# A change to a kernel

A Trainium2 kernel in Tile. Each change is traced through the code before it is run; then its result is given, and at the end why.

## The inputs

From the reference program:

~~~python
D_MODEL = 1024
BATCH = 1
SEQ = 1024
DEPTH = 1
CHUNK = 64
Q_BLOCK = 128
GMLP_BLOCK = 128
A_GROUPS = 4
A_GDIM = 64
A_WIDTH = A_GROUPS * A_GDIM
B_HEADS = 4
B_QK_DIM = 64
B_V_DIM = 2 * B_QK_DIM
B_WIDTH = B_HEADS * B_V_DIM
C_HEADS = 4
C_HEAD_DIM = 64
C_WIDTH = C_HEADS * C_HEAD_DIM
IDX_HEADS = 8
IDX_DIM = 32
TOPK_MAX = 256
MIX_WIDTH = A_WIDTH + B_WIDTH + C_WIDTH
FFN_HIDDEN = -(-8 * D_MODEL // (3 * 256)) * 256
OFF_A_U = 0
OFF_A_V = OFF_A_U + A_WIDTH
OFF_B_Q = OFF_A_V + A_WIDTH
OFF_B_K = OFF_B_Q + B_HEADS * 2 * B_QK_DIM
OFF_B_V = OFF_B_K + B_HEADS * 2 * B_QK_DIM
OFF_C_Q = OFF_B_V + B_WIDTH
OFF_C_K = OFF_C_Q + C_WIDTH
OFF_C_V = OFF_C_K + C_WIDTH
OFF_I_Q = OFF_C_V + C_WIDTH
OFF_I_K = OFF_I_Q + IDX_HEADS * IDX_DIM
OFF_I_W = OFF_I_K + IDX_DIM
IN_WIDTH = OFF_I_W + IDX_HEADS
DEEPNORM_ALPHA = (2 * DEPTH) ** 0.25
DEEPNORM_BETA = (8 * DEPTH) ** -0.25
LN_EPS = 1e-5
kernel_name = 'hybrid_gmlp_diffattn_dsa_deepnorm'
_drawn_inputs = setup_inputs
def setup_inputs(seed: int = 0) -> dict:
    key = jax.random.key(seed)
    ks = jax.random.split(key, 20)
    f32 = jnp.float32
    nrm = lambda k, shape: jax.random.normal(k, shape, dtype=f32)
    return {
        'x': nrm(ks[0], (BATCH, SEQ, D_MODEL)),
        'w_in': nrm(ks[1], (DEPTH, D_MODEL, IN_WIDTH)) * D_MODEL ** -0.5,
        'gmlp_w_s': nrm(ks[2], (DEPTH, A_GROUPS, GMLP_BLOCK, GMLP_BLOCK)) * GMLP_BLOCK ** -0.5,
        'gmlp_b_s': 1.0 + 0.1 * nrm(ks[3], (DEPTH, A_GROUPS, GMLP_BLOCK)),
        'gmlp_ln_g': 1.0 + 0.05 * nrm(ks[4], (DEPTH, A_GROUPS, A_GDIM)),
        'gmlp_ln_b': 0.02 * nrm(ks[5], (DEPTH, A_GROUPS, A_GDIM)),
        'lam_q1': 0.1 * nrm(ks[6], (DEPTH, B_QK_DIM)),
        'lam_k1': 0.1 * nrm(ks[7], (DEPTH, B_QK_DIM)),
        'lam_q2': 0.1 * nrm(ks[8], (DEPTH, B_QK_DIM)),
        'lam_k2': 0.1 * nrm(ks[9], (DEPTH, B_QK_DIM)),
        'diff_subln_g': 1.0 + 0.05 * nrm(ks[10], (DEPTH, B_V_DIM)),
        'w_out': nrm(ks[11], (DEPTH, MIX_WIDTH, D_MODEL)) * MIX_WIDTH ** -0.5 * DEEPNORM_BETA,
        'ln1_g': 1.0 + 0.05 * nrm(ks[12], (DEPTH, D_MODEL)),
        'ln1_b': 0.02 * nrm(ks[13], (DEPTH, D_MODEL)),
        'w_gu': nrm(ks[14], (DEPTH, D_MODEL, 2 * FFN_HIDDEN)) * D_MODEL ** -0.5,
        'w_down': nrm(ks[15], (DEPTH, FFN_HIDDEN, D_MODEL)) * FFN_HIDDEN ** -0.5 * DEEPNORM_BETA,
        'ln2_g': 1.0 + 0.05 * nrm(ks[16], (DEPTH, D_MODEL)),
        'ln2_b': 0.02 * nrm(ks[17], (DEPTH, D_MODEL)),
    }
def setup_inputs(seed=0):
    import zlib
    import numpy as np
    out = dict(_drawn_inputs(seed))
    spreads = {}
    factors = {'gmlp_b_s': 3.781,
     'gmlp_ln_g': 8.0,
     'gmlp_ln_b': 37.243,
     'lam_q1': 200.0,
     'lam_k1': 2.678,
     'lam_k2': 200.0,
     'diff_subln_g': 3.55,
     'ln2_b': 2.881}
    for name, (base, spread) in spreads.items():
        noise = np.random.default_rng([zlib.crc32(name.encode()), seed]).standard_normal(out[name].shape)
        drawn = base * np.exp(spread * noise) if base else spread * noise
        out[name] = jnp.asarray(drawn.astype(out[name].dtype))
    for name, factor in factors.items():
        out[name] = (out[name] * factor).astype(out[name].dtype)
    return out
~~~

## The kernel

This version passes the check below.

~~~python
import math
from contextlib import ExitStack
import concourse.bass as bass
import concourse.tile as tile
from concourse import mybir
from concourse.masks import make_identity
from concourse._compat import with_exitstack
F32 = mybir.dt.float32
F32R = mybir.dt.float32r
BF16 = mybir.dt.bfloat16
I32 = mybir.dt.int32
AF = mybir.ActivationFunctionType
OP = mybir.AluOpType
AX = mybir.AxisListType
P = 128
S = 1024
DM = 1024
NT = S // P
KC = DM // P
FF = 2816
NF = FF // P
G = 2
B_Q, B_K, B_V = 512, 1024, 1536
C_Q, C_K, C_V = 2048, 2304, 2560
I_Q, I_K, I_W = 2816, 3072, 3104
IN_W = 3112
NH = 4
SLOPES = [2.0 ** (-2.0 * (h + 1)) for h in range(NH)]
TOPK = 256
ALPHA = 2.0 ** 0.25
LAM_INIT = 0.8 - 0.6 * math.exp(0.0)
EPS = 1e-5
BIG = 3.0e38
GC = math.sqrt(2.0 / math.pi)
SEL_BLOCKS = [2, 3, 4, 5, 6, 7]
def pieces(n):
    r = []
    o = 0
    while o < n:
        w = min(512, n - o)
        r.append((o, max(w, 256)))
        o += w
    return r
@with_exitstack
def trunk(
    ctx: ExitStack,
    tc: tile.TileContext,
    x, w_in, w_s, b_s, a_g, a_b, lq1, lk1, lq2, lk2, sub_g,
    w_out, ln1_g, ln1_b, w_gu, w_down, ln2_g, ln2_b, out,
):
    nc = tc.nc
    x2 = x[0]
    win = w_in[0].rearrange("(k p) e -> p k e", p=P)
    wout = w_out[0].rearrange("(k p) d -> p k d", p=P)
    wgu = w_gu[0].rearrange("(k p) f -> p k f", p=P)
    wdn = w_down[0]
    pool = ctx.enter_context(tc.tile_pool(name="pool", bufs=1))
    psum = ctx.enter_context(tc.tile_pool(name="psum", bufs=2, space=bass.MemoryType.PSUM))
    dram = ctx.enter_context(tc.tile_pool(name="dram", bufs=1, space=bass.MemoryType.DRAM))
    def tl(tag, bufs, name, shape=(P, 1024), dt=F32):
        return pool.tile(list(shape), dt, tag=tag, bufs=bufs, name=name)
    def st(name, shape=(P, 1024), dt=F32R):
        return tl("st", 12, name, shape, dt)
    def pp(name, shape=(P, 1024), dt=F32):
        return tl("p", 4, name, shape, dt)
    def vt(name, shape=(P, 4, 256)):
        return tl("v", 3, name, shape)
    def big(name):
        return tl("big", 4, name, (P, KC, 512), F32R)
    def small(name, w=1, dt=F32, bufs=5):
        return pool.tile([P, w], dt, tag=f"s_{name}", bufs=bufs, name=name)
    def ps_mm(name):
        return psum.tile([P, 512], F32, tag="mm", bufs=2, name=name)
    def ps_tr(name):
        return psum.tile([P, 512], F32, tag="tr", bufs=2, name=name)
    def ps_qk(name):
        return psum.tile([P, 512], F32, tag="qk", bufs=3, name=name)
    def ps_av(name):
        return psum.tile([P, 512], F32, tag="av", bufs=1, name=name)
    def f(ap):
        return ap.bitcast(F32)
    V, A, GP = nc.vector, nc.scalar, nc.gpsimd
    def sub(eng, o, a, b):
        eng.tensor_tensor(o, a, b, OP.subtract)
    def rawload(src, name, shape):
        raw = tl("raw", 2, f"raw_{name}", shape)
        nc.sync.dma_start(raw, src)
        return raw
    def wsplit(raw, name, shape, lo_eng, hi=None, lo=None):
        if hi is None:
            hi = tl("hi", 3, f"hi_{name}", shape, F32R)
            lo = tl("lo", 3, f"lo_{name}", shape, F32R)
        if lo_eng is GP:
            GP.tensor_scalar(hi, raw, 1.0, 1.0, op0=OP.mult, op1=OP.mult)
        else:
            A.activation(hi, raw, AF.Copy)
        sub(lo_eng, lo, raw, f(hi))
        return hi, lo
    def wload(src, name, shape, lo_eng, hi=None, lo=None):
        return wsplit(rawload(src, name, shape), name, shape, lo_eng, hi, lo)
    def mm3(ps, lh, ll, rh, rl, first, last):
        nc.tensor.matmul(ps, lh, rh, start=first, stop=False)
        nc.tensor.matmul(ps, lh, rl, start=False, stop=False)
        nc.tensor.matmul(ps, ll, rh, start=False, stop=last)
    def row_bcast(vec, n):
        return bass.AP(tensor=vec.tensor, offset=vec.offset, ap=[[0, P], [1, n]])
    ident = pool.tile([P, P], F32, name="ident")
    make_identity(nc, ident)
    mhalf = pool.tile([P, 8], F32, name="mhalf")
    V.memset(mhalf, -0.5)
    def rsqrt(o, var, eps, w, pre=None):
        t = small(f"rv{w}", w)
        if pre is None:
            V.tensor_scalar(t, var, eps, None, op0=OP.add)
        else:
            V.tensor_scalar(t, var, pre, eps, op0=OP.mult, op1=OP.add)
        GP.tensor_tensor(o, t, mhalf[:, 0:w], OP.pow)
    xTh = [big(f"xTh{i}") for i in range(2)]
    xTl = [big(f"xTl{i}") for i in range(2)]
    def transpose_split(src, th, tl_, col, wide=False):
        for q in range(0, KC, 4):
            ps = (ps_qk if wide else ps_tr)("pst")
            for j in range(4):
                nc.tensor.transpose(ps[:, j * P:(j + 1) * P], src[:, (q + j) * P:(q + j + 1) * P], ident)
            v = ps.rearrange("p (a b) -> p a b", a=4)
            o = th[:, q:q + 4, col:col + P]
            A.activation(o, v, AF.Copy)
            sub(V, tl_[:, q:q + 4, col:col + P], v, f(o))
    MK = 72
    xr = []
    for t in range(NT):
        xr.append(st(f"x_{t}", dt=F32))
        nc.sync.dma_start(xr[t], x2[t * P:(t + 1) * P, :])
        if t == 3:
            riq = [rawload(win[:, :, I_Q:I_Q + P], "iq0", [P, KC, P])]
            rk = tl("raw", 2, "raw_ik", (P, KC, MK))
            nc.sync.dma_start(rk[:, :, 0:32], win[:, :, I_K:I_K + 32])
            nc.sync.dma_start(rk[:, :, 32:72], win[:, :, I_K:I_K + 40])
    for t in range(NT):
        transpose_split(xr[t], xTh[t // 4], xTl[t // 4], (t % 4) * P, t % 2 == 0)
    dist = tl("dist", 1, "dist")
    di = pp("di", dt=I32)
    GP.iota(di, pattern=[[-1, S]], base=896, channel_multiplier=1)
    dn = pp("dn")
    V.tensor_copy(dist, di)
    V.tensor_scalar(dn, dist, -1.0, None, op0=OP.mult)
    V.tensor_tensor(dist, dist, dn, OP.min)
    V.memset(dist[0:64, 960:1024], -BIG)
    def proj_t(wh, wl, m, half, w0=0, w=512):
        ps = ps_mm("psp")
        for k in range(KC):
            mm3(ps[0:m, w0:w0 + w], wh[:, k, 0:m], wl[:, k, 0:m],
                xTh[half][:, k, w0:w0 + w], xTl[half][:, k, w0:w0 + w], k == 0, k == KC - 1)
        return ps
    ikh, ikl = wsplit(rk, "ik", [P, KC, MK], GP)
    kst = st("kst")
    iwT = pp("iwT", (8, S))
    for half in range(2):
        ps = proj_t(ikh, ikl, MK, half)
        sl = slice(half * 512, half * 512 + 512)
        A.activation(kst[0:64, sl], ps[0:64], AF.Copy)
        sub(V, kst[64:128, sl], ps[0:64], f(kst[0:64, sl]))
        V.tensor_scalar(iwT[:, sl], ps[64:72], 0.0625, None, op0=OP.mult)
    iw = pool.tile([P, NT, 8], F32, name="iw")
    pw = ps_tr("psw")
    for t in range(NT):
        nc.tensor.transpose(pw[:, t * 8:(t + 1) * 8], iwT[:, t * P:(t + 1) * P], ident[0:8, 0:8])
    V.tensor_copy(iw, pw[:, 0:64].rearrange("p (a b) -> p a b", a=NT))
    qst = []
    for c in range(2):
        if c == 1:
            riq.append(rawload(win[:, :, I_Q + P:I_Q + 2 * P], "iq1", [P, KC, P]))
        wh, wl = wsplit(riq[c], f"iq{c}", [P, KC, P], GP)
        hq = st(f"hq{c}", (P, 768))
        lq = st(f"lq{c}", (P, 768))
        for half, w0, w in ((0, 256, 256), (1, 0, 512)):
            ps = proj_t(wh, wl, P, half, w0, w)
            o = half * 512 + w0 - 256
            A.activation(hq[:, o:o + w], ps[:, w0:w0 + w], AF.Copy)
            sub(V, lq[:, o:o + w], ps[:, w0:w0 + w], f(hq[:, o:o + w]))
        for j in range(4):
            q = st(f"qst{c}_{j}", (P, 768))
            for r in range(4):
                srct = hq if r % 2 == 0 else lq
                nc.sync.dma_start(f(q[32 * r:32 * r + 32, :]), f(srct[32 * j:32 * j + 32, :]))
            qst.append(q)
    lamv = []
    for nm, (a, b) in enumerate(((lq1, lk1), (lq2, lk2))):
        ta = pp("la", (P, 64))
        tb = pp("lb", (P, 64))
        nc.sync.dma_start(ta, row_bcast(a, 64))
        nc.sync.dma_start(tb, row_bcast(b, 64))
        V.tensor_tensor(ta, ta, tb, OP.mult)
        r = small(f"lr{nm}", 1, bufs=1)
        V.tensor_reduce(out=r, in_=ta, axis=AX.X, op=OP.add)
        A.activation(r, r, AF.Exp)
        lamv.append(r)
    neglam = small("neglam", 1, bufs=1)
    sub(V, neglam, lamv[1], lamv[0])
    V.tensor_scalar(neglam, neglam, LAM_INIT, None, op0=OP.subtract)
    subg = pool.tile([P, P], F32, name="subg")
    nc.sync.dma_start(subg, row_bcast(sub_g, P))
    V.tensor_scalar(subg, subg, 1.0 - LAM_INIT, None, op0=OP.mult)
    def proj_n(col, evac):
        ws = [wload(win[:, g * 4:(g + 1) * 4, col:col + 256], f"n{col}_{g}", [P, 4, 256], GP) for g in range(2)]
        yield
        for t in range(0, NT, 2):
            ps = ps_mm("psn")
            for r in range(2):
                sl = slice((t % 4 + r) * P, (t % 4 + r) * P + P)
                o = ps[:, 256 * r:256 * r + 256]
                for k in range(KC):
                    wh, wl = ws[k // 4]
                    mm3(o, xTh[t // 4][:, k, sl], xTl[t // 4][:, k, sl],
                        wh[:, k % 4], wl[:, k % 4], k == 0, k == KC - 1)
            evac(t, ps)
            yield
    def values(col, name, tiles):
        def ev(t, ps):
            v = ps.rearrange("p (a b) -> p a b", a=2)
            for m in range(2):
                if t == 0:
                    tiles.append(vt(f"{name}{m}", (P, NT, P)))
                A.activation(tiles[m][:, t:t + 2], v[:, :, m * P:m * P + P], AF.Copy)
        return proj_n(col, ev)
    mixd = [dram.tile([P, DM], F32, name=f"mixd{i}") for i in range(NT)]
    x1d = [dram.tile([P, DM], F32, name=f"x1d{i}") for i in range(NT)]
    sc_all = tl("sc", 1, "sc_all", (P, 4224))
    SC = {}
    o = 0
    for i in SEL_BLOCKS:
        SC[i] = sc_all[:, o:o + P * (i + 1)]
        o += P * (i + 1)
    def index():
      for i in SEL_BLOCKS:
        n = P * (i + 1)
        for h in range(8):
            r = pp("rl")
            for o, w in pieces(n):
                ps = ps_qk("psi")
                nc.tensor.matmul(ps[:, 0:w], qst[h][:, (i - 2) * P:(i - 1) * P], kst[:, o:o + w], start=True, stop=True)
                w = min(w, n - o)
                A.activation(r[:, o:o + w], ps[:, 0:w], AF.Relu)
            wcol = iw[:, i, h:h + 1]
            if h == 0:
                GP.tensor_scalar(SC[i], r[:, 0:n], wcol, 1.0, op0=OP.mult, op1=OP.mult)
            elif h == 1:
                GP.tensor_scalar(r[:, 0:n], r[:, 0:n], wcol, 1.0, op0=OP.mult, op1=OP.mult)
                GP.tensor_tensor(SC[i], SC[i], r[:, 0:n], OP.add)
            else:
                V.scalar_tensor_tensor(SC[i], r[:, 0:n], wcol, SC[i], op0=OP.mult, op1=OP.add)
            if h == 7:
                V.memset(SC[i][0:64, n - 64:n], -BIG)
            yield
    def gmlp():
        wsr = pp("wsr", (P, 4, P))
        nc.sync.dma_start(wsr, w_s[0].rearrange("g t s -> t g s"))
        gm = st("gm", dt=F32)
        wst = gm[:, 0:512].rearrange("p (g c) -> p g c", g=4)
        pt = ps_tr("psg")
        for g in range(4):
            nc.tensor.transpose(pt[:, g * P:(g + 1) * P], wsr[:, g], ident)
        V.tensor_copy(wst, pt.rearrange("p (a b) -> p a b", a=4))
        V.memset(wst[64:128, :, 0:64], 0.0)
        ga = gm[:, 512:1024].rearrange("p (g c) -> p g c", g=2)
        nc.sync.dma_start(ga[:, 0], row_bcast(a_g, 256))
        nc.sync.dma_start(ga[:, 1], row_bcast(a_b, 256))
        bs = small("bs", 4, bufs=1)
        with nc.allow_non_contiguous_dma("bias columns"):
            nc.sync.dma_start(bs, b_s[0].rearrange("g t -> t g"))
        def gelu2(ps):
            tt = st("g1", (P, 2, 512), F32)
            t0, t1 = tt[:, 0], tt[:, 1]
            A.activation(t0, ps, AF.Copy)
            A.activation(t1, t0, AF.Square)
            V.tensor_scalar(t1, t1, 0.044715 * GC, GC, op0=OP.mult, op1=OP.add)
            V.tensor_tensor(t1, t1, t0, OP.mult)
            A.activation(t1, t1, AF.Tanh)
            V.scalar_tensor_tensor(t1, t1, 1.0, t0, op0=OP.add, op1=OP.mult)
            return t0, t1
        sgs = [st(f"sg{q}", (P, 2, 512), F32) for q in range(2)]
        def q8(ap):
            return ap.rearrange("p (g c) -> p g c", g=8)
        def ev_v(t, ps):
            t0, t1 = gelu2(ps)
            mu = small("gmu", 8, bufs=2)
            va = small("gva", 8, bufs=2)
            rs = small("grs", 8, bufs=2)
            V.tensor_reduce(out=mu, in_=q8(t1), axis=AX.X, op=OP.add)
            V.tensor_scalar(mu, mu, 1.0 / 64, None, op0=OP.mult)
            V.tensor_tensor(q8(t1), q8(t1), mu[:, :, None].to_broadcast([P, 8, 64]), OP.subtract)
            A.activation(t0, t1, AF.Square)
            V.tensor_reduce(out=va, in_=q8(t0), axis=AX.X, op=OP.add)
            rsqrt(rs, va, 4.0 * EPS, 8, pre=1.0 / 64)
            V.tensor_tensor(q8(t1), q8(t1), rs[:, :, None].to_broadcast([P, 8, 64]), OP.mult)
            t2 = t1.rearrange("p (r c) -> p r c", r=2)
            GP.tensor_tensor(t2, t2, ga[:, 0:1].to_broadcast([P, 2, 256]), OP.mult)
            GP.tensor_tensor(t2, t2, ga[:, 1:2].to_broadcast([P, 2, 256]), OP.add)
            sg = ps_tr("sg")
            for r in range(2):
                for g in range(4):
                    o = 256 * r + 64 * g
                    nc.tensor.matmul(sg[:, o:o + 64], wst[:, g], t1[:, o:o + 64], start=True, stop=True)
            sd = sgs[t // 4][:, (t // 2) % 2]
            b4 = bs[:, None, :, None].to_broadcast([P, 2, 4, 64])
            V.tensor_tensor(sd.rearrange("p (r g c) -> p r g c", r=2, g=4), sg.rearrange("p (r g c) -> p r g c", r=2, g=4), b4, OP.add)
        gv = proj_n(256, ev_v)
        def ev_u(t, ps):
            t0, t1 = gelu2(ps)
            V.scalar_tensor_tensor(t1, t1, 0.5, sgs[t // 4][:, (t // 2) % 2], op0=OP.mult, op1=OP.mult)
            for r in range(2):
                nc.sync.dma_start(mixd[t + r][:, 0:256], t1[:, 256 * r:256 * r + 256])
        return gv, proj_n(0, ev_u)
    ACT_B = [5, 6, 7]
    DVE_B = [2, 3, 4]
    NB = 3
    keys = {}
    for e in "da":
        keys[e] = pool.tile([P, NB], I32, name=f"key_{e}")
        V.memset(keys[e], 0)
    lim = pool.tile([P, NB], F32, name="lim")
    for j, i in enumerate(ACT_B):
        V.memset(lim[:, j:j + 1], 2.0 * (TOPK - 0.25) - P * (i + 1))
    junk_d = pool.tile([P, P * (DVE_B[-1] + 1)], BF16, name="junk_d")
    junk_a = pool.tile([P, S], BF16, name="junk_a")
    def as_float(dst, k):
        t = small("bt", NB, I32, 2)
        V.tensor_scalar(t, k, 31, 0x7FFFFFFF, op0=OP.arith_shift_right, op1=OP.bitwise_and)
        V.scalar_tensor_tensor(dst, k, -1, t, op0=OP.bitwise_xor, op1=OP.bitwise_xor)
    zero = pool.tile([P, NB], I32, name="zero")
    V.memset(zero, 0)
    flips = {}
    def bisect(b, e):
        key = keys[e]
        cnt = small(f"cnt_{e}", NB, F32, 2)
        fl = small(f"fl_{e}", NB, I32, 2)
        if b == 31:
            cf = zero
        else:
            cf = small(f"cf_{e}", NB, I32, 2)
            V.scalar_tensor_tensor(cf, key, 1 << b, flips[e], op0=OP.bitwise_or, op1=OP.bitwise_xor)
        if e == "d":
            for j, i in enumerate(DVE_B):
                V.tensor_scalar(junk_d[:, 0:P * (i + 1)], SC[i], f(cf)[:, j:j + 1], None,
                                op0=OP.is_ge, op1=OP.add, accum_out=cnt[:, j:j + 1])
            V.tensor_scalar(fl, cnt, TOPK - 0.25, None, op0=OP.is_ge)
        else:
            for j, i in enumerate(ACT_B):
                A.activation(junk_a[:, 0:P * (i + 1)], SC[i], AF.Sign, bias=f(cf)[:, j:j + 1], accum_out=cnt[:, j:j + 1])
            V.tensor_tensor(fl, cnt, lim, OP.is_ge)
        V.scalar_tensor_tensor(key, fl, b, key, op0=OP.logical_shift_left, op1=OP.bitwise_or)
        if b == 31:
            m = pool.tile([P, NB], I32, name=f"flip_{e}")
            V.tensor_scalar(m, key, 31, 0x7FFFFFFF, op0=OP.arith_shift_right, op1=OP.bitwise_and)
            V.tensor_scalar(m, m, -1 if e == "d" else 0x7FFFFFFF, None, op0=OP.bitwise_xor)
            flips[e] = m
    def settle():
        key = keys["a"]
        lo = small("nlo", NB, I32, 1)
        hi = small("nhi", NB, I32, 1)
        ca = small("nca", NB, I32, 1)
        V.tensor_scalar(lo, key, 0xFFFF, None, op0=OP.bitwise_and)
        V.tensor_scalar(lo, lo, 1, None, op0=OP.add)
        V.tensor_scalar(hi, key, 16, 0xFFFF, op0=OP.logical_shift_right, op1=OP.bitwise_and)
        V.tensor_scalar(ca, lo, 16, None, op0=OP.logical_shift_right)
        V.tensor_tensor(hi, hi, ca, OP.add)
        V.tensor_scalar(lo, lo, 0xFFFF, None, op0=OP.bitwise_and)
        nxt = small("nxt", NB, I32, 1)
        V.scalar_tensor_tensor(nxt, hi, 16, lo, op0=OP.logical_shift_left, op1=OP.bitwise_or)
        cf = small("ncf", NB, I32, 1)
        as_float(cf, nxt)
        cnt = small("ncnt", NB, F32, 1)
        for j, i in enumerate(ACT_B):
            junk = pp("junk", dt=F32)
            V.tensor_scalar(junk[:, 0:P * (i + 1)], SC[i], f(cf)[:, j:j + 1], None,
                            op0=OP.is_ge, op1=OP.add, accum_out=cnt[:, j:j + 1])
        fl = small("nfl", NB, I32, 1)
        V.tensor_scalar(fl, cnt, TOPK - 0.25, None, op0=OP.is_ge)
        V.copy_predicated(key, fl, nxt)
    thrs = {}
    def select(i):
        e = "d" if i in DVE_B else "a"
        j = (DVE_B if e == "d" else ACT_B).index(i)
        if e not in thrs:
            thrs[e] = pool.tile([P, NB], I32, name=f"thr_{e}")
            as_float(thrs[e], keys[e])
        n = P * (i + 1)
        th = f(thrs[e])[:, j:j + 1]
        eq = pp("eq")[:, 0:n]
        cum = pp("cum")[:, 0:n]
        nj = small("need", bufs=2)
        V.tensor_scalar(eq, SC[i], th, None, op0=OP.is_gt, op1=OP.add, accum_out=nj)
        V.tensor_scalar(nj, nj, -1.0, float(TOPK), op0=OP.mult, op1=OP.add)
        V.tensor_scalar(eq, SC[i], th, None, op0=OP.is_equal)
        V.tensor_tensor_scan(cum, eq, eq, 0.0, OP.add, OP.bypass)
        V.scalar_tensor_tensor(eq, cum, nj, eq, op0=OP.is_gt, op1=OP.mult)
        V.scalar_tensor_tensor(eq, SC[i], th, eq, op0=OP.is_lt, op1=OP.add)
        V.scalar_tensor_tensor(SC[i], eq, -BIG, dist[:, S - n:S], op0=OP.mult, op1=OP.min)
    def q_stacks(col, scales, name, res):
        wh, wl = wload(win[:, :, col:col + P], name, [P, KC, P], GP)
        yield
        q0 = st(f"{name}_0")
        q1 = st(f"{name}_1")
        res += [q0, q1]
        for half in range(2):
            ps = proj_t(wh, wl, P, half)
            sl = slice(half * 512, half * 512 + 512)
            A.activation(q0[0:64, sl], ps[0:64], AF.Copy, scale=scales[0])
            A.activation(q1[64:128, sl], ps[64:128], AF.Copy, scale=scales[1])
            V.scalar_tensor_tensor(q0[64:128, sl], ps[0:64], scales[0], f(q0[0:64, sl]), op0=OP.mult, op1=OP.subtract)
            V.scalar_tensor_tensor(q1[0:64, sl], ps[64:128], scales[1], f(q1[64:128, sl]), op0=OP.mult, op1=OP.subtract)
            yield
    def k_stacks(col, name, rh, rl):
        wh, wl = wload(win[:, :, col:col + P], name, [P, KC, P], GP)
        yield
        kh = [st(f"{name}_h{m}") for m in range(2)]
        kl = [st(f"{name}_l{m}") for m in range(2)]
        rh += kh
        rl += kl
        for half in range(2):
            ps = proj_t(wh, wl, P, half)
            sl = slice(half * 512, half * 512 + 512)
            for m in range(2):
                a = slice(64 * m, 64 * m + 64)
                b = slice(64 - 64 * m, 128 - 64 * m)
                A.activation(kh[m][a, sl], ps[a], AF.Copy)
                sub(V, kl[m][a, sl], ps[a], f(kh[m][a, sl]))
                nc.sync.dma_start(f(kh[m][b, sl]), f(kh[m][a, sl]))
                nc.sync.dma_start(f(kl[m][b, sl]), f(kl[m][a, sl]))
            yield
    def softmax(i, q, kh, kl, bias, slope):
        n = P * (i + 1)
        p = pp("p")
        nm = None
        sm = small("sm")
        for o, w in pieces(n):
            ps = ps_qk("psq")
            nc.tensor.matmul(ps[:, 0:w], q[:, i * P:(i + 1) * P], kh[:, o:o + w], start=True, stop=False)
            nc.tensor.matmul(ps[:, 0:w], q[:, i * P:(i + 1) * P], kl[:, o:o + w], start=False, stop=True)
            w = min(w, n - o)
            prev = BIG if nm is None else nm
            nm = small(f"nm{o}")
            V.tensor_tensor_reduce(out=p[:, o:o + w], in0=ps[:, 0:w], in1=bias[:, o:o + w], scale=-slope, scalar=prev,
                                   op0=OP.add, op1=OP.min, accum_out=nm)
        A.activation(p[:, 0:n], p[:, 0:n], AF.Exp, bias=nm, scale=-1.0, accum_out=sm)
        return p, sm
    def attend(i, a, vsl, ps):
        nk = i + 1
        for j0 in range(0, nk, 4):
            jn = min(4, nk - j0)
            pt = ps_tr("psa")
            for j in range(jn):
                nc.tensor.transpose(pt[:, j * P:(j + 1) * P], a[:, (j0 + j) * P:(j0 + j + 1) * P], ident)
            at = tl("at", 3, "at", (P, 512))
            A.activation(at[:, 0:jn * P], pt[:, 0:jn * P], AF.Copy)
            for j in range(jn):
                nc.tensor.matmul(ps, at[:, j * P:(j + 1) * P], vsl(j0 + j), start=(j0 + j == 0), stop=(j0 + j == nk - 1))
    def diff_unit(h, i, qs, kh, kl, vb):
        n = P * (i + 1)
        bias = dist[:, S - n:S]
        p1, s1 = softmax(i, qs[0], kh[0], kl[0], bias, SLOPES[h])
        p2, s2 = softmax(i, qs[1], kh[1], kl[1], bias, SLOPES[h])
        r1, r2 = small("r1"), small("r2")
        V.reciprocal(r2, s2)
        V.scalar_tensor_tensor(r2, s1, neglam, r2, op0=OP.mult, op1=OP.mult)
        V.scalar_tensor_tensor(p1[:, 0:n], p2[:, 0:n], r2, p1[:, 0:n], op0=OP.mult, op1=OP.add)
        V.reciprocal(r1, s1)
        ps = ps_av("pso")
        attend(i, p1, lambda j: vb[:, j], ps[:, 0:P])
        ss = small("ss")
        A.activation(junk_a[:, 0:P], ps[:, 0:P], AF.Square, scale=r1, accum_out=ss)
        rs = small("rs")
        rsqrt(rs, ss, EPS, 1, pre=1.0 / P)
        V.tensor_tensor(rs, rs, r1, OP.mult)
        ob = tl("o", 2, "ob", (P, P))
        V.scalar_tensor_tensor(ob, ps[:, 0:P], rs, subg, op0=OP.mult, op1=OP.mult)
        nc.sync.dma_start(mixd[i][:, 256 + h * P:256 + (h + 1) * P], ob)
    bits = list(range(31, -1, -1))
    def bisect_steps(n):
        for _ in range(min(n, len(bits))):
            b = bits.pop(0)
            bisect(b, "a")
            bisect(b, "d")
            if not bits:
                settle()
    def run(gen, n=100):
        for _ in range(n):
            if next(gen, 0) == 0:
                break
    def stream(gens):
        gens = list(gens)
        for j, g in enumerate(gens):
            if j == 0:
                run(g, 1)
            k = 0
            for _ in g:
                k += 1
                if k == 1 and j + 1 < len(gens):
                    run(gens[j + 1], 1)
                yield
    def heads(qcol, kcol, scales, name):
        r = ([], [], [])
        return r, [q_stacks(qcol, scales, f"{name}q", r[0]), k_stacks(kcol, f"{name}k", r[1], r[2])]
    vb, vc = [[], []], []
    v01, v23, vcg = values(B_V, "vb0", vb[0]), values(B_V + 256, "vb2", vb[1]), values(C_V, "vc", vc)
    hb, gb = zip(*[heads(B_Q + h * P, B_K + h * P, [0.125 / SLOPES[h]] * 2, f"b{h}") for h in range(NH)])
    hc, gc = zip(*[heads(C_Q + c * P, C_K + c * P, [0.125 / SLOPES[2 * c], 0.125 / SLOPES[2 * c + 1]], f"c{c}")
                   for c in range(2)])
    ix = index()
    fill = stream([v01, *gb[0], *gb[1], *gb[2], v23, *gb[3], vcg, *gc[0]])
    for q in range(6):
        run(ix, 8)
        run(fill, 1)
    nfill = [6, 8, 4, 8]
    nstep = [10, 12, 7, 3]
    for h in range(NH):
        qs, kh, kl = hb[h]
        if h == 0:
            run(fill, 2)
            nfill[0] -= 2
        for i in range(NT):
            diff_unit(h, i, qs, kh, kl, vb[h // 2][h % 2])
            run(fill, nfill[h] * (i + 1) // NT - nfill[h] * i // NT)
            bisect_steps(nstep[h] * (i + 1) // NT - nstep[h] * i // NT)
            if h == 3 and i in (5, 6):
                select(i - 3)
    gv, gu = gmlp()
    fill = stream([gv, gu, *gc[1]])
    def dsa_pair(c, i):
        n = P * (i + 1)
        bias = SC[i] if i in SC else dist[:, S - n:S]
        oc = tl("o", 2, "oc", (P, P))
        q, kh, kl = hc[c]
        ps = ps_av("psc")
        for m in range(2):
            h = 2 * c + m
            p, r = softmax(i, q[m], kh[m], kl[m], bias, SLOPES[h])
            V.reciprocal(r, r)
            hs = slice(64 * m, 64 * m + 64)
            attend(i, p, lambda j: vc[c][:, j, hs], ps[:, hs])
            V.tensor_scalar(oc[:, hs], ps[:, hs], r, None, op0=OP.mult)
        nc.sync.dma_start(mixd[i][:, 768 + c * P:768 + (c + 1) * P], oc)
    def layer_norm(z, gt, bt, eps, add_eng, parts=1):
        stt = small("lst", 12, bufs=2)
        mv = small("lmv", 2, bufs=2)
        for q in range(2):
            V.bn_stats(stt[:, 6 * q:6 * q + 6], z[:, 512 * q:512 * q + 512])
        V.bn_aggr(mv, stt)
        rs = small("lrs", 1, bufs=2)
        rsqrt(rs, mv[:, 1:2], eps, 1)
        nb = small("lnb", 1, bufs=2)
        V.scalar_tensor_tensor(nb, mv[:, 0:1], -1.0, rs, op0=OP.mult, op1=OP.mult)
        w = DM // parts
        for q in range(parts):
            sl = slice(q * w, q * w + w)
            A.activation(z[:, sl], z[:, sl], AF.Identity, bias=nb, scale=rs)
            V.tensor_tensor(z[:, sl], z[:, sl], gt[:, sl], OP.mult)
            add_eng.tensor_tensor(z[:, sl], z[:, sl], bt[:, sl], OP.add)
            yield sl
    def load_gb(g, b, name, alloc):
        gt = alloc(f"{name}g")
        bt = alloc(f"{name}b")
        nc.sync.dma_start(gt, row_bcast(g, DM))
        nc.sync.dma_start(bt, row_bcast(b, DM))
        return gt, bt
    zs, ms = [None] * NT, [None] * NT
    wo = [[], []]
    x1Th, x1Tl = [None] * 2, [None] * 2
    def mix_in(t):
        mx = tl("raw", 2, "mx")
        nc.sync.dma_start(mx, mixd[t])
        nh, nl, shp = f"mTh{t}", f"mTl{t}", (P, KC, P)
        if t == 4:
            ms[t] = st(nh, shp), st(nl, shp)
        elif t == 3:
            ms[t] = pp(nh, shp, F32R), pp(nl, shp, F32R)
        else:
            ms[t] = tl("hi", 3, nh, shp, F32R), tl("lo", 3, nl, shp, F32R)
        transpose_split(mx, *ms[t], 0)
    def z_in(t):
        zs[t] = vt("z0", (P, DM)) if t == 0 else st(f"z{t}", dt=F32) if t < 3 else pp("z3") if t == 3 else zb[:, t - 4]
        A.dma_start(zs[t], x2[t * P:(t + 1) * P, :])
    def out_half(t, d):
        mh, ml = ms[t]
        ps = ps_mm("psz")
        for k in range(KC):
            wh, wl = wo[d][k // 2]
            mm3(ps, mh[:, k], ml[:, k], wh[:, k % 2], wl[:, k % 2], k == 0, k == KC - 1)
        zz = zs[t][:, d * 512:(d + 1) * 512]
        V.scalar_tensor_tensor(zz, zz, ALPHA, ps, op0=OP.mult, op1=OP.add)
    def finish1(t):
        run(layer_norm(zs[t], g1t, b1t, EPS, V))
        nc.sync.dma_start(x1d[t], zs[t])
        transpose_split(zs[t], x1Th[t // 4], x1Tl[t // 4], (t % 4) * P)
    for i in range(NT):
        dsa_pair(0, i)
        if i <= 3:
            select(i + 4)
        run(fill, 12 * (i + 1) // NT - 12 * i // NT)
    run(fill)
    x1Th[0], x1Tl[0] = big("x1Th0"), big("x1Tl0")
    w0h, w0l = big("wo0h"), big("wo0l")
    for g in range(4):
        sl = slice(2 * g, 2 * g + 2)
        wo[0].append(wload(wout[:, sl, 0:512], f"wo0_{g}", [P, 2, 512], GP, w0h[:, sl], w0l[:, sl]))
    for i in range(NT):
        dsa_pair(1, i)
        if 4 <= i <= 6:
            mix_in(i - 4)
            z_in(i - 4)
            out_half(i - 4, 0)
    g1t, b1t = load_gb(ln1_g, ln1_b, "ln1", lambda n: vt(n, (P, DM)))
    mix_in(3)
    z_in(3)
    out_half(3, 0)
    for g in range(4):
        sl = slice(2 * g, 2 * g + 2)
        wo[1].append(wload(wout[:, sl, 512:1024], f"wo1_{g}", [P, 2, 512], V,
                           st(f"wo1h_{g}", (P, 2, 512)), st(f"wo1l_{g}", (P, 2, 512))))
    zb = tl("sc", 1, "zb", (P, 4, DM))
    for t in range(4):
        z_in(t + 4)
        out_half(t, 1)
        mix_in(t + 4)
        finish1(t)
    for t in range(4, 8):
        out_half(t, 0)
    x1Th[1], x1Tl[1] = big("x1Th1"), big("x1Tl1")
    for t in range(4, 8):
        out_half(t, 1)
        finish1(t)
    ya = tl("sc", 1, "ya", (P, 4, DM))
    ys = [ya[:, t] for t in range(4)] + [vt(f"y{t}", (P, DM)) for t in range(4, 7)] + [tl("dist", 1, "y7")]
    for t in range(NT):
        nc.sync.dma_start(ys[t], x1d[t])
    def ffn_up(c):
        gh, gl = wload(wgu[:, :, c * P:(c + 1) * P], f"wg{c}", [P, KC, P], V)
        uh, ul = wload(wgu[:, :, FF + c * P:FF + (c + 1) * P], f"wu{c}", [P, KC, P], V)
        t = pp("silu")
        h = st("gh")
        l = st("gl")
        for half in range(2):
            hs = slice(half * 512, half * 512 + 512)
            pg = ps_qk("pg")
            for k in range(KC):
                mm3(pg, gh[:, k], gl[:, k], x1Th[half][:, k], x1Tl[half][:, k], k == 0, k == KC - 1)
            pu = ps_qk("pu")
            for k in range(KC):
                mm3(pu, uh[:, k], ul[:, k], x1Th[half][:, k], x1Tl[half][:, k], k == 0, k == KC - 1)
            th = t[:, hs]
            A.activation(th, pg, AF.Tanh, scale=0.5)
            V.scalar_tensor_tensor(th, th, 1.0, pg, op0=OP.add, op1=OP.mult)
            V.tensor_tensor(th, th, pu, OP.mult)
            A.activation(h[:, hs], th, AF.Copy)
            sub(V, l[:, hs], th, f(h[:, hs]))
        return h, l
    groups = [2] * 9 + [4]
    c0 = 0
    for g, gn in enumerate(groups):
        last = g == len(groups) - 1
        hs = [ffn_up(c0 + c) for c in range(gn)]
        if last:
            g2t, b2t = load_gb(ln2_g, ln2_b, "ln2", pp)
        ws = []
        for c in range(gn):
            src = wdn[(c0 + c) * P:(c0 + c + 1) * P, :]
            if last:
                ws.append(wload(src, f"wd{g}_{c}", [P, DM], V, st(f"wdh{c}"), st(f"wdl{c}")) if c % 2 else wload(src, f"wd{g}_{c}", [P, DM], V))
            else:
                ws.append(wload(src, f"wd{g}_{c}", [P, DM], V))
        c0 += gn
        for t in range(NT):
            sl = slice(t * P, t * P + P)
            for d in range(2):
                ps = (ps_mm if d == 0 else ps_tr)("psd")
                ds_ = slice(d * 512, d * 512 + 512)
                for c in range(gn):
                    mm3(ps, hs[c][0][:, sl], hs[c][1][:, sl], ws[c][0][:, ds_], ws[c][1][:, ds_], c == 0, c == gn - 1)
                if g == 0:
                    V.scalar_tensor_tensor(ys[t][:, ds_], ys[t][:, ds_], 2.0 * ALPHA, ps, op0=OP.mult, op1=OP.add)
                else:
                    V.tensor_tensor(ys[t][:, ds_], ys[t][:, ds_], ps, OP.add)
            if last:
                end = t == NT - 1
                for cs in layer_norm(ys[t], g2t, b2t, 4.0 * EPS, V if end else GP, 2 if end else 1):
                    nc.sync.dma_start(out[0, t * P:(t + 1) * P, cs], ys[t][:, cs])
_INS = ['x', 'w_in', 'gmlp_w_s', 'gmlp_b_s', 'gmlp_ln_g', 'gmlp_ln_b', 'lam_q1', 'lam_k1', 'lam_q2', 'lam_k2',
        'diff_subln_g', 'w_out', 'ln1_g', 'ln1_b', 'w_gu', 'w_down', 'ln2_g', 'ln2_b']
_OUTS = [((1, S, DM), 'float32')]
def kernel(**inputs):
    import numpy as _np
    import concourse.bacc as _bacc
    import concourse.tile as _tile
    from concourse import mybir as _mybir
    from concourse.bass_utils import run_bass_kernel_spmd as _run
    nc = _bacc.Bacc("TRN2", target_bir_lowering=False, num_devices=1)
    arrays, args = {}, []
    for name in _INS:
        a = _np.ascontiguousarray(inputs[name])
        arrays[f"in_{name}_dram"] = a
        args.append(nc.dram_tensor(f"in_{name}_dram", a.shape, _mybir.dt.from_np(a.dtype), kind="ExternalInput").ap())
    for i, (shape, dtype) in enumerate(_OUTS):
        dt = _mybir.dt.from_np(_np.dtype(dtype))
        args.append(nc.dram_tensor(f"out_{i}_dram", shape, dt, kind="ExternalOutput").ap())
    with _tile.TileContext(nc) as tc:
        trunk(tc, *args)
    r = _run(nc, [arrays], core_ids=[0])
    return r.results[0]["out_0_dram"]
~~~

## The check

Each version is built for the chip and then run in the instruction-level simulator with its race detector on. The run must end, and the outputs must be finite and agree with the reference within bounds. A version can fail by a data race, a semaphore race, a deadlock, NaN or inf, wrong values, a read of memory that it has not written, or a refusal by the build. The simulator fills memory that was never written with NaN and refuses most reads of bytes that still belong to an earlier tile. Tile gives a tile its slot at its first write; tiles of one tag take their slots in the order in which the code first writes them, while other ready work may be reordered; a deadlock over slots is found when the kernel is built. The race detector takes semaphore waits and drains, with what follows from them, as order. Queue order serves between TensorE's matmuls and transposes, except in the row-tile case below; on another engine it does not order a compute instruction's write after an earlier compute instruction's read, whatever the distance. It also counts as data races, when nothing orders them, two engines on one PSUM bank and 32-partition quadrant, reads included; two matmuls from different row tiles of one tiling mode into one bank and quadrant; and two Pool instructions in which different Q7 cores both read or both write the same 16 partitions, the cores being counted from each operand's start partition. A wait on an engine's compute instruction covers its earlier compute instructions. Most reads of SBUF or PSUM bytes last written under another tensor's name are refused, padding included.

## Change 1, to the kernel above

~~~diff
--- before.py
+++ after.py
@@ -57,12 +57,13 @@
     pool = ctx.enter_context(tc.tile_pool(name="pool", bufs=1))
     psum = ctx.enter_context(tc.tile_pool(name="psum", bufs=2, space=bass.MemoryType.PSUM))
     dram = ctx.enter_context(tc.tile_pool(name="dram", bufs=1, space=bass.MemoryType.DRAM))
+    LO = 4
     def tl(tag, bufs, name, shape=(P, 1024), dt=F32):
         return pool.tile(list(shape), dt, tag=tag, bufs=bufs, name=name)
     def st(name, shape=(P, 1024), dt=F32R):
-        return tl("st", 12, name, shape, dt)
+        return tl("st", 11, name, shape, dt)
     def pp(name, shape=(P, 1024), dt=F32):
-        return tl("p", 4, name, shape, dt)
+        return tl("p", 6, name, shape, dt)
     def vt(name, shape=(P, 4, 256)):
         return tl("v", 3, name, shape)
     def big(name):
@@ -82,22 +83,22 @@
     V, A, GP = nc.vector, nc.scalar, nc.gpsimd
     def sub(eng, o, a, b):
         eng.tensor_tensor(o, a, b, OP.subtract)
-    def rawload(src, name, shape):
-        raw = tl("raw", 2, f"raw_{name}", shape)
-        nc.sync.dma_start(raw, src)
-        return raw
-    def wsplit(raw, name, shape, lo_eng, hi=None, lo=None):
+    def rawload(src, name, shape, lo=None):
+        if lo is None:
+            lo = tl("lo", LO, f"lo_{name}", shape, F32R)
+        nc.sync.dma_start(f(lo), src)
+        return lo
+    def wsplit(lo, name, shape, lo_eng, hi=None):
         if hi is None:
             hi = tl("hi", 3, f"hi_{name}", shape, F32R)
-            lo = tl("lo", 3, f"lo_{name}", shape, F32R)
         if lo_eng is GP:
-            GP.tensor_scalar(hi, raw, 1.0, 1.0, op0=OP.mult, op1=OP.mult)
+            GP.tensor_scalar(hi, f(lo), 1.0, 1.0, op0=OP.mult, op1=OP.mult)
         else:
-            A.activation(hi, raw, AF.Copy)
-        sub(lo_eng, lo, raw, f(hi))
+            A.activation(hi, f(lo), AF.Copy)
+        sub(lo_eng, lo, f(lo), f(hi))
         return hi, lo
     def wload(src, name, shape, lo_eng, hi=None, lo=None):
-        return wsplit(rawload(src, name, shape), name, shape, lo_eng, hi, lo)
+        return wsplit(rawload(src, name, shape, lo), name, shape, lo_eng, hi)
     def mm3(ps, lh, ll, rh, rl, first, last):
         nc.tensor.matmul(ps, lh, rh, start=first, stop=False)
         nc.tensor.matmul(ps, lh, rl, start=False, stop=False)
@@ -133,9 +134,9 @@
         nc.sync.dma_start(xr[t], x2[t * P:(t + 1) * P, :])
         if t == 3:
             riq = [rawload(win[:, :, I_Q:I_Q + P], "iq0", [P, KC, P])]
-            rk = tl("raw", 2, "raw_ik", (P, KC, MK))
-            nc.sync.dma_start(rk[:, :, 0:32], win[:, :, I_K:I_K + 32])
-            nc.sync.dma_start(rk[:, :, 32:72], win[:, :, I_K:I_K + 40])
+            rk = tl("lo", LO, "lo_ik", (P, KC, MK), F32R)
+            nc.sync.dma_start(f(rk[:, :, 0:32]), win[:, :, I_K:I_K + 32])
+            nc.sync.dma_start(f(rk[:, :, 32:72]), win[:, :, I_K:I_K + 40])
     for t in range(NT):
         transpose_split(xr[t], xTh[t // 4], xTl[t // 4], (t % 4) * P, t % 2 == 0)
     dist = tl("dist", 1, "dist")
@@ -171,8 +172,8 @@
         if c == 1:
             riq.append(rawload(win[:, :, I_Q + P:I_Q + 2 * P], "iq1", [P, KC, P]))
         wh, wl = wsplit(riq[c], f"iq{c}", [P, KC, P], GP)
-        hq = st(f"hq{c}", (P, 768))
-        lq = st(f"lq{c}", (P, 768))
+        hq = pp(f"hq{c}", (P, 768), F32R)
+        lq = pp(f"lq{c}", (P, 768), F32R)
         for half, w0, w in ((0, 256, 256), (1, 0, 512)):
             ps = proj_t(wh, wl, P, half, w0, w)
             o = half * 512 + w0 - 256
@@ -243,10 +244,7 @@
                 A.activation(r[:, o:o + w], ps[:, 0:w], AF.Relu)
             wcol = iw[:, i, h:h + 1]
             if h == 0:
-                GP.tensor_scalar(SC[i], r[:, 0:n], wcol, 1.0, op0=OP.mult, op1=OP.mult)
-            elif h == 1:
-                GP.tensor_scalar(r[:, 0:n], r[:, 0:n], wcol, 1.0, op0=OP.mult, op1=OP.mult)
-                GP.tensor_tensor(SC[i], SC[i], r[:, 0:n], OP.add)
+                V.tensor_scalar(SC[i], r[:, 0:n], wcol, None, op0=OP.mult)
             else:
                 V.scalar_tensor_tensor(SC[i], r[:, 0:n], wcol, SC[i], op0=OP.mult, op1=OP.add)
             if h == 7:
@@ -414,9 +412,9 @@
         wh, wl = wload(win[:, :, col:col + P], name, [P, KC, P], GP)
         yield
         kh = [st(f"{name}_h{m}") for m in range(2)]
-        kl = [st(f"{name}_l{m}") for m in range(2)]
+        kl = st(f"{name}_l")
         rh += kh
-        rl += kl
+        rl += [kl[0:64], kl[64:128]]
         for half in range(2):
             ps = proj_t(wh, wl, P, half)
             sl = slice(half * 512, half * 512 + 512)
@@ -424,11 +422,10 @@
                 a = slice(64 * m, 64 * m + 64)
                 b = slice(64 - 64 * m, 128 - 64 * m)
                 A.activation(kh[m][a, sl], ps[a], AF.Copy)
-                sub(V, kl[m][a, sl], ps[a], f(kh[m][a, sl]))
+                sub(V, kl[a, sl], ps[a], f(kh[m][a, sl]))
                 nc.sync.dma_start(f(kh[m][b, sl]), f(kh[m][a, sl]))
-                nc.sync.dma_start(f(kl[m][b, sl]), f(kl[m][a, sl]))
             yield
-    def softmax(i, q, kh, kl, bias, slope):
+    def softmax(i, m, q, kh, kl, bias, slope):
         n = P * (i + 1)
         p = pp("p")
         nm = None
@@ -436,7 +433,7 @@
         for o, w in pieces(n):
             ps = ps_qk("psq")
             nc.tensor.matmul(ps[:, 0:w], q[:, i * P:(i + 1) * P], kh[:, o:o + w], start=True, stop=False)
-            nc.tensor.matmul(ps[:, 0:w], q[:, i * P:(i + 1) * P], kl[:, o:o + w], start=False, stop=True)
+            nc.tensor.matmul(ps[:, 0:w], q[64 * m:64 * m + 64, i * P:(i + 1) * P], kl[:, o:o + w], start=False, stop=True)
             w = min(w, n - o)
             prev = BIG if nm is None else nm
             nm = small(f"nm{o}")
@@ -458,8 +455,8 @@
     def diff_unit(h, i, qs, kh, kl, vb):
         n = P * (i + 1)
         bias = dist[:, S - n:S]
-        p1, s1 = softmax(i, qs[0], kh[0], kl[0], bias, SLOPES[h])
-        p2, s2 = softmax(i, qs[1], kh[1], kl[1], bias, SLOPES[h])
+        p1, s1 = softmax(i, 0, qs[0], kh[0], kl[0], bias, SLOPES[h])
+        p2, s2 = softmax(i, 1, qs[1], kh[1], kl[1], bias, SLOPES[h])
         r1, r2 = small("r1"), small("r2")
         V.reciprocal(r2, s2)
         V.scalar_tensor_tensor(r2, s1, neglam, r2, op0=OP.mult, op1=OP.mult)
@@ -534,7 +531,7 @@
         ps = ps_av("psc")
         for m in range(2):
             h = 2 * c + m
-            p, r = softmax(i, q[m], kh[m], kl[m], bias, SLOPES[h])
+            p, r = softmax(i, m, q[m], kh[m], kl[m], bias, SLOPES[h])
             V.reciprocal(r, r)
             hs = slice(64 * m, 64 * m + 64)
             attend(i, p, lambda j: vc[c][:, j, hs], ps[:, hs])
@@ -567,7 +564,7 @@
     wo = [[], []]
     x1Th, x1Tl = [None] * 2, [None] * 2
     def mix_in(t):
-        mx = tl("raw", 2, "mx")
+        mx = tl("lo", LO, "mx")
         nc.sync.dma_start(mx, mixd[t])
         nh, nl, shp = f"mTh{t}", f"mTl{t}", (P, KC, P)
         if t == 4:
@@ -575,7 +572,7 @@
         elif t == 3:
             ms[t] = pp(nh, shp, F32R), pp(nl, shp, F32R)
         else:
-            ms[t] = tl("hi", 3, nh, shp, F32R), tl("lo", 3, nl, shp, F32R)
+            ms[t] = tl("hi", 3, nh, shp, F32R), tl("lo", LO, nl, shp, F32R)
         transpose_split(mx, *ms[t], 0)
     def z_in(t):
         zs[t] = vt("z0", (P, DM)) if t == 0 else st(f"z{t}", dt=F32) if t < 3 else pp("z3") if t == 3 else zb[:, t - 4]
~~~

### Trace

1. The hunks in order.
 - `LO = 4`; tag `st` goes from 12 to 11 bufs and tag `p` from 4 to 6.
 - `rawload`/`wsplit`/`wload`: tag `raw` goes away; the DMA lands in the `lo` tile, which is then subtracted in place.
 - `rk` becomes a `lo` tile of shape (P, KC, 72).
 - `hq`, `lq` move from `st` to `p`.
 - `index`: h == 0 moves to VectorE, and h == 1 joins the accumulating branch.
 - `k_stacks`: one `kl` tile, 64 partitions per m, with no mirror DMA of the low part.
 - `softmax` gains `m`; its second matmul contracts 64 rows. Three callers are changed.
 - `mix_in`: `mx` moves to `lo`, and `mTl` uses `LO`.

2. Space per partition. Each tile of these tags takes 4096 bytes at most: `raw` -8192, `lo` +4096, `st` -4096, `p` +8192. The sum is 0, so the total does not change.

3. In-place split. `nc.sync.dma_start(f(lo), src)` writes the tile, `GP.tensor_scalar(hi, f(lo), ...)` or `A.activation(hi, f(lo), AF.Copy)` reads it, and `sub(lo_eng, lo, f(lo), f(hi))` reads and writes the same addresses. Does the subtraction overwrite bytes that the `hi` copy still reads? It also reads `hi`, which is that copy's output, so it starts only after the copy has ended. Within the subtraction each element is read at its own address, and the bitcast keeps the tensor's name. The matmul sees the F32R result, written last. This closes the overwrite question.

4. Index weight. `V.tensor_scalar(SC[i], r[:, 0:n], wcol, None, op0=OP.mult)` takes SBUF operands and a [P, 1] fp32 scalar, which is legal. At h == 0 it writes all n columns of `SC[i]`, and at h == 1 `scalar_tensor_tensor` reads them. The values are as before.

5. Low-part keys. For m = 0 the high part of q sits in `q0[0:64]`, for m = 1 in `q1[64:128]`. `sub(V, kl[a, sl], ps[a], ...)` with a = 64m..64m+63 fills exactly the rows that `rl += [kl[0:64], kl[64:128]]` returns. The slice `q[64 * m:64 * m + 64, ...]` names the same partitions, so the product is q_hi times k_lo. The omitted q_lo times k_lo is second order in the rounding. Does the 64-row matmul collide with a row tile in its bank? Its only partner in the group is the 128-row matmul of another tiling mode. The m = 1 tile gets a bank only after that bank's previous reader, `tensor_tensor_reduce`, has ended. This closes too.

6. `lo` slots. A `proj_n` holds 2 and a prefetched q takes 1: 3 of 4. gv with gu holds 4 of 4, while `hi` with 3 bufs waits; gv's remaining matmuls need no later `hi`, so that wait ends. In `mix_in(2)`: mTl0, mTl1, mx, mTl2 make 4. In `mix_in(3)`: three mTl plus mx make 4, with mTh3/mTl3 in `p`. In `mix_in(7)`: mTl5, mTl6, mx, mTl7 make 4. The count suffices.

7. `p` slots. iwT, hq0, lq0, hq1, lq1 are at most 5 of 6, each read out by DMA or transpose before long. Nothing blocks.

8. `st` slots early. kst and eight qst are 9. Six `run(fill, 1)` give four yields of v01 and two of `q_stacks`, so q0 and q1 make 11 of 11. The three tiles of the first `k_stacks` come after all 48 index steps are emitted, and those steps release the nine. This fits.

9. `st` slots at the output projection. `wo[1]` takes eight tiles (`wo1h_g`, `wo1l_g`, g = 0..3), read until `out_half(7, 1)`. z1 and z2 are two more, live until `finish1(1)` and `finish1(2)`. `mix_in(4)` at t = 0 adds `mTh4` and `mTl4`. That is 8 + 2 + 2 = 12 against 11, so `mTl4` must wait. Can z1 be released meanwhile? Its last readers are the transposes in `finish1(1)`, which write tag `tr` with 2 bufs. The transposes of `mix_in(4)` come earlier in that tag, two tiles for q = 0 and 4, and each is read by `sub(V, tl_[...], v, f(o))` into the blocked `mTl4`. Both `tr` slots stay held, so the transposes of `finish1(0)` and `finish1(1)` get none, and z1 and z2 stay live. The cycle is closed: `mTl4` waits on z1, z1 waits on `tr`, and `tr` waits on `mTl4`.

10. `st` slots in the last FFN group. `groups = [2] * 9 + [4]` gives gn = 4. Each `ffn_up` returns `st("gh")` and `st("gl")`: 8 tiles. For c = 1 and 3, `wload(..., st(f"wdh{c}"), st(f"wdl{c}"))` adds 4, so 12 again. The loop `for c in range(gn)` inside `for t in range(NT)` reads all of them at t = 0, and each is read again at t = 7. With the lo-first order the twelfth first write is `wdh3`. No other `st` tile can go before t = 7, and the first accumulation group at t = 0 cannot end without `wdh3`. With 12 bufs this fitted exactly; with 11 it waits on itself whatever the reordering.

11. Weighing. The values of the new key layout and the in-place split hold. The reduction of `st` to 11 meets two places that need 12 live tiles at once. The first is a cycle through `tr`, the second holds by count alone on every schedule. The saving of one `kl` tile per head helps neither place, since no key stacks are live there. Slot waits are settled while the kernel is built, so the forecast is a deadlock found by the build.

Verdict before the run: it deadlocks (chance of passing: 3 in 100).

### Result

The version deadlocked.

~~~text
DeadlockException: Deadlock detected!
Tile mTl4_6344 (needed by I-6351, InstTensorTensor from kernel.py::85) is waiting for a slot of tag 'st' of pool 'pool' (bufs=11); all of that tag's slots are held by mTh4_6343, wo1h_0_6293, wo1h_1_6298, wo1h_2_6303, wo1h_3_6308, wo1l_0_6294, wo1l_1_6299, wo1l_2_6304, wo1l_3_6309, z1_6019, z2_6138.
Tile pst_6374 (needed by I-6375, InstMatmult from kernel.py::125) is waiting for a slot of tag 'tr' of pool 'psum' (bufs=2); all of that tag's slots are held by pst_6345, pst_6352.
Tile ya_6936 (needed by I-6941, InstDMACopy from kernel.py::632) is waiting for a slot of tag 'sc' of pool 'pool' (bufs=1); all of that tag's slots are held by zb_6313.
If the tiles on a line above must be live at the same time, raise bufs= for their tag or give some of them another tag.
  line 702, in kernel: with _tile.TileContext(nc) as tc:
~~~

## Why change 1 failed

Another version passed the same check. Against the failing version (the hunks that bear on the fault; 5 others are left out):

~~~diff
--- before.py
+++ after.py
@@ -564,15 +563,13 @@
     wo = [[], []]
     x1Th, x1Tl = [None] * 2, [None] * 2
     def mix_in(t):
-        mx = tl("lo", LO, "mx")
+        mx = tl("raw", 2, "mx")
         nc.sync.dma_start(mx, mixd[t])
         nh, nl, shp = f"mTh{t}", f"mTl{t}", (P, KC, P)
-        if t == 4:
-            ms[t] = st(nh, shp), st(nl, shp)
-        elif t == 3:
+        if t in (3, 4):
             ms[t] = pp(nh, shp, F32R), pp(nl, shp, F32R)
         else:
-            ms[t] = tl("hi", 3, nh, shp, F32R), tl("lo", LO, nl, shp, F32R)
+            ms[t] = tl("hi", 3, nh, shp, F32R), tl("lo", 3, nl, shp, F32R)
         transpose_split(mx, *ms[t], 0)
     def z_in(t):
         zs[t] = vt("z0", (P, DM)) if t == 0 else st(f"z{t}", dt=F32) if t < 3 else pp("z3") if t == 3 else zb[:, t - 4]
@@ -662,7 +659,8 @@
         for c in range(gn):
             src = wdn[(c0 + c) * P:(c0 + c + 1) * P, :]
             if last:
-                ws.append(wload(src, f"wd{g}_{c}", [P, DM], V, st(f"wdh{c}"), st(f"wdl{c}")) if c % 2 else wload(src, f"wd{g}_{c}", [P, DM], V))
+                loc = {1: st, 3: pp}.get(c)
+                ws.append(wload(src, f"wd{g}_{c}", [P, DM], V, loc(f"wdh{c}", dt=F32R), loc(f"wdl{c}", dt=F32R)) if loc else wload(src, f"wd{g}_{c}", [P, DM], V))
             else:
                 ws.append(wload(src, f"wd{g}_{c}", [P, DM], V))
         c0 += gn
~~~

The change lowers tag `st` with `return tl("st", 11, name, shape, dt)`, but the output projection needs twelve such tiles at once. Eight are `wo1h_g` and `wo1l_g`, read until `out_half(7, 1)`. `z1` and `z2` live until their `finish1`. At t = 0 `mix_in(4)` takes `ms[t] = st(nh, shp), st(nl, shp)`, so 8 + 2 + 2 = 12. The message lists the eleven holders, and `mTl4_6344` is the twelfth.

The wait closes on itself. `mix_in(4)` fills both `tr` banks, `pst_6345` and `pst_6352`. Each is freed only after `sub(V, tl_[...], v, f(o))` has written `mTl4`. The later transpose tile `pst_6374`, likely that of `finish1(0)`, needs one of them. Without them `finish1(1)` and `finish1(2)` cannot release `z1` or `z2`. The line for `ya_6936` follows: `zb_6313` keeps `sc`.

In the original kernel twelve bufs held this set exactly.

No hunk shown changes the eleven; the repair writes `if t in (3, 4): ms[t] = pp(...)`, so `st` needs ten and `p` holds mTh3, mTl3, z3, mTh4, mTl4, five at once; the failing version gives `p` six bufs, and the repair's count is not printed. That cures the cycle. Moving c = 3 to `pp` in the last FFN group likewise leaves 8 + 2 = 10. The rule that a tile gets its slot at its first write comes from the check's text, the holders from the message.

On a chip. The build stops while the instructions are being ordered, so no program exists and nothing reaches a chip.

The trace in hindsight. The forecast was right. Step 9 decided it: its count of 8 + 2 + 2 against 11, and its cycle through `tr`, match the listed holders and the waiting `pst_6374`. Step 10's second fault recounts as 8 + 4 = 12 with `wdh3` last, because the DMA writes `wdl3` first. The message does not mention it, so it is not run; the passing version lacks it, since `{1: st, 3: pp}` takes two tiles out of `st`. Nothing was executed, so the value and race arguments of steps 3 to 5 stay unsettled by this result.

To carry over. When a change lowers a tag's bufs, recount the live tiles at every later user of that tag, not only where the change saves one. Where a tile is written from a PSUM tag, check whether releasing the slots it waits for needs that same PSUM tag.
